# A change to a kernel

A Trainium2 kernel in Tile. Each change is traced through the code before it is run; then its result is given, and at the end why.

## The inputs

From the reference program:

~~~python
D_MODEL = 1024
BATCH = 1
SEQ = 512
DEPTH = 2
GRID_W = 64
CTX_LEN = 256
N_MIXERS = 2
N_ATTN_LAYERS = (DEPTH + N_MIXERS - 1) // N_MIXERS
N_RET_LAYERS = DEPTH // N_MIXERS
HEAD_DIM = 64
N_HEADS = D_MODEL // HEAD_DIM
N_KV_HEADS = N_HEADS // 4
GQA_GROUP = N_HEADS // N_KV_HEADS
WINDOW = 128
ATTN_BLOCK = 128
ATTN_PROJ = (N_HEADS + 2 * N_KV_HEADS) * HEAD_DIM
RET_HEADS = D_MODEL // 256
RET_QK_DIM = D_MODEL // RET_HEADS
RET_V_DIM = 2 * D_MODEL // RET_HEADS
RET_VWIDTH = 2 * D_MODEL
RET_CHUNK = 128
RET_PROJ = 2 * D_MODEL + 2 * RET_VWIDTH
D_FF = -(-8 * D_MODEL // (3 * 256)) * 256
ROPE_BASE = 10000.0
EPS = 1e-6
NEG_INF = -1e30
kernel_name = 'hybrid_swa_sink_retention_dit'
_drawn_inputs = setup_inputs
def setup_inputs(seed: int = 0) -> dict:
    key = jax.random.key(seed)
    ks = jax.random.split(key, 19)
    f32 = jnp.float32
    def nrm(k, shape, scale):
        return jax.random.normal(k, shape, f32) * scale
    gamma = 1.0 - 2.0 ** (-5.0 - np.arange(RET_HEADS))
    decay_init = jnp.asarray(np.log(gamma / (1.0 - gamma)), dtype=f32)
    return {
        'x': nrm(ks[0], (BATCH, SEQ, D_MODEL), 1.0),
        'c': nrm(ks[1], (BATCH, D_MODEL), 1.0),
        'ctx': nrm(ks[2], (BATCH, CTX_LEN, D_MODEL), 1.0),
        'c_ctx': nrm(ks[3], (D_MODEL,), 1.0),
        'ada_w': nrm(ks[4], (DEPTH, D_MODEL, 6 * D_MODEL), 0.5 * D_MODEL ** -0.5),
        'ada_b': nrm(ks[5], (DEPTH, 6 * D_MODEL), 0.02),
        'norm1_g': 1.0 + nrm(ks[6], (DEPTH, D_MODEL), 0.02),
        'norm2_g': 1.0 + nrm(ks[7], (DEPTH, D_MODEL), 0.02),
        'ffn_w_in': nrm(ks[8], (DEPTH, D_MODEL, 2 * D_FF), D_MODEL ** -0.5),
        'ffn_w_out': nrm(ks[9], (DEPTH, D_FF, D_MODEL), D_FF ** -0.5),
        'attn_w_qkv': nrm(ks[10], (N_ATTN_LAYERS, D_MODEL, ATTN_PROJ), D_MODEL ** -0.5),
        'attn_q_norm': 1.0 + nrm(ks[11], (N_ATTN_LAYERS, HEAD_DIM), 0.02),
        'attn_k_norm': 1.0 + nrm(ks[12], (N_ATTN_LAYERS, HEAD_DIM), 0.02),
        'attn_sink': nrm(ks[13], (N_ATTN_LAYERS, N_HEADS), 0.5),
        'attn_w_o': nrm(ks[14], (N_ATTN_LAYERS, N_HEADS * HEAD_DIM, D_MODEL), (N_HEADS * HEAD_DIM) ** -0.5),
        'ret_w_qkvg': nrm(ks[15], (N_RET_LAYERS, D_MODEL, RET_PROJ), D_MODEL ** -0.5),
        'ret_decay_logit': decay_init[None, None, :] + nrm(ks[16], (N_RET_LAYERS, 2, RET_HEADS), 0.01),
        'ret_gn_g': 1.0 + nrm(ks[17], (N_RET_LAYERS, RET_VWIDTH), 0.02),
        'ret_w_o': nrm(ks[18], (N_RET_LAYERS, RET_VWIDTH, D_MODEL), RET_VWIDTH ** -0.5),
    }
def setup_inputs(seed=0):
    import zlib
    import numpy as np
    out = dict(_drawn_inputs(seed))
    spreads = {}
    factors = {'norm1_g': 7.681,
     'norm2_g': 6.412,
     'attn_q_norm': 8.0,
     'attn_k_norm': 8.0,
     'attn_sink': 8.0,
     'ret_gn_g': 8.0}
    for name, (base, spread) in spreads.items():
        noise = np.random.default_rng([zlib.crc32(name.encode()), seed]).standard_normal(out[name].shape)
        drawn = base * np.exp(spread * noise) if base else spread * noise
        out[name] = jnp.asarray(drawn.astype(out[name].dtype))
    for name, factor in factors.items():
        out[name] = (out[name] * factor).astype(out[name].dtype)
    return out
~~~

## The kernel

This version passes the check below. Parts that the changes do not touch are left out, as marked.

~~~python
import math
from contextlib import ExitStack
import concourse.bass as bass
import concourse.tile as tile
from concourse import mybir
from concourse._compat import with_exitstack
F32 = mybir.dt.float32
F32R = mybir.dt.float32r
BF16 = mybir.dt.bfloat16
AF = mybir.ActivationFunctionType
ALU = mybir.AluOpType
P = 128
D = 1024
KT = D // P
SX = 512
SC = 256
HD = 64
NH = 16
NKV = 4
# ... lines 20 to 25 stand in the diff
WO_ADA = [(0, d) for d in range(8)]
SPLIT_AT = (2, 4)
HALVES = (slice(0, 256), slice(256, 512))
C_ADAB = 0
# ... lines 30 to 37 left out
N_SMALL = C_C + 16
NM = 7
# ... lines 40 to 46 stand in the diff
    NTOK = (SX, SC)
    grid = ctx.enter_context(tc.tile_pool(name="grid", bufs=1, side="right"))
    nc.vector.memset(grid.tile([P, 56], F32, name="off_grid"), 0.0)
    cp = ctx.enter_context(tc.tile_pool(name="cp", bufs=1, reuse_waits="tile"))
    rp = ctx.enter_context(tc.tile_pool(name="rp", bufs=1, reuse_waits="tile"))
    psJ = ctx.enter_context(tc.tile_pool(name="psJ", bufs=1, reuse_waits="tile", space=PSUM))
    def T(pool, cols, tag, bufs, dt=F32):
        return pool.tile([P, cols], dt, tag=tag, bufs=bufs, name=tag)
    def pj(n=512):
        return T(psJ, 512, "pj", 2)[:, :n]
# ... lines 57 to 60 left out
    ones = cp.tile([P, P], F32, name="ones_sb")
    nc.gpsimd.memset(ones, 1.0)
    eps = sm_t[:, C_EPS:C_EPS + 1]
# ... lines 64 to 69 stand in the diff
    nc.vector.tensor_scalar(qk_gain[:, 0:1], sm_t[:, C_QG:C_QG + 1], -0.25, None, op0=mult)
    nc.vector.tensor_scalar(qk_gain[:, 1:2], sm_t[:, C_KG:C_KG + 1], -2.0, None, op0=mult)
    nsink = cp.tile([P, NH], F32, name="nsink")
# ... lines 73 to 75 left out
    def after(ins, others):
        for o in others:
            tc.add_manual_dep(ins.ins, o.ins.name, order, reason="table set turn")
    def ln_exp_turn():
        pre = nc.scalar.preload_act_table_set("natural_log_exp_and_others")
        after(pre, turn["silu"])
        turn.update(pre=pre, lnexp=[], silu=[])
    def lnexp(*args, **kw):
        ins = nc.scalar.activation(*args, **kw)
# ... lines 85 to 88 left out
        ins = nc.scalar.activation(out_, in_, AF.Silu)
        after(ins, turn["silu"][:1] or turn["lnexp"])
        turn["silu"].append(ins)
    def fold_gain(l, s, which, d0=0, d1=8):
        g0 = (2 * l + which) * 8
        nc.vector.scalar_tensor_tensor(acol[l, s, which][:, d0:d1], mods[l, s][:, 3 * which + 1, d0:d1], 1.0,
                                       gm2[:, g0 + d0:g0 + d1], add, mult)
    wpos, wsel, ring = [0], [0], []
    def w_raw(pool=None, bufs=2):
        raw = T(pool or rp, 1024, "wraw", bufs)
        nc.sync.dma_start(raw, wst[wpos[0]])
        wpos[0] += 1
        return raw
    def w_parts(pool, own=2):
        bufs = own
        if ring:
            pool, bufs = ring[wsel[0] % len(ring)], 2
        elif wsel[0] % (2 + own) < 2:
            pool, bufs = rp, 2
        wsel[0] += 1
        return T(pool, 1024, "whi", bufs, F32R), T(pool, 1024, "wlo", bufs, F32R)
    def next_w(pool, own=2, raw=None, behind=(), late=()):
        raw = raw or w_raw()
        w = w_parts(pool, own)
        after(split(raw, *w, behind), late)
        return w
    def mm3(o, w, x, first, last):
        whi, wlo = w
        xhi, xlo = x
        nc.tensor.matmul(o, whi, xhi, start=first, stop=False)
        nc.tensor.matmul(o, wlo, xhi, start=False, stop=False)
        return nc.tensor.matmul(o, whi, xlo, start=False, stop=last)
# ... lines 121 to 123 left out
    def project_pair(ws, hs, os, between=None, at=2):
# ... lines 125 to 129 left out
    def split(t, hi, lo, behind=()):
        after(nc.scalar.copy(hi, t), behind)
        return nc.vector.tensor_tensor(lo, t, hi, op=sub)
    def load_stream(s, engines=(nc.sync, nc.sync)):
        res = []
# ... lines 135 to 148 left out
    def t_sq(n):
        return T(rp, 512, "sq", 2)[:, :n]
    def t_hn(n):
        return T(rp, 512, "hn", 2)[:, :n]
    def t_y(s):
        return T(rp, NTOK[s], f"y{s}", 1)
    def neg_half_rstd(y, z, tot, count, behind=()):
        after(lnexp(y, tot, AF.Ln, scale=1.0 / count, bias=eps), behind)
        lnexp(y, y, AF.Exp, scale=-0.5)
        ins = nc.scalar.activation(z, y, AF.Square, scale=0.5 / math.sqrt(count))
# ... lines 159 to 161 left out
    ssq = [None, None]
    def add_square(s, k, t, c=slice(None), eng=nc.vector, tmp=t_sq, fresh=True):
        if k == 0:
            if fresh:
                ssq[s] = t_y(s)
            return nc.scalar.activation(ssq[s][:, c], t[:, c], AF.Square)
        sq = tmp(NTOK[s])[:, c]
        ins = nc.scalar.activation(sq, t[:, c], AF.Square)
        eng.tensor_tensor(ssq[s][:, c], ssq[s][:, c], sq, op=add)
        return ins
    def rms(s, c=slice(None), bank=pj, behind=()):
        y = ssq[s][:, c]
        n = y.shape[1]
        tot = bank()[:, :n]
        after(nc.tensor.matmul(tot, ones, y, start=True, stop=True), behind)
        return neg_half_rstd(y, t_sq(n), tot, D)
    hpool = [None, None]
    def t_h(s):
        return T(hpool[s] or hpool[0], 512, ("h", "hc")[s], (16, 8)[s], F32R)
    def off_grid(pool, cols):
        nc.gpsimd.memset(T(pool, cols, "off%d" % cols, 1), 0.0)
    def h_tiles(s):
        hi = t_h(s)
# ... lines 185 to 187 left out
    def modulate(l, s, which, k, res, h, c=slice(None), t=None, behind=()):
# ... lines 189 to 192 left out
        hi, lo = h[0][:, c], h[1][:, c]
        b = mods[l, s][:, 3 * which, k:k + 1]
        nc.scalar.activation(hi, t, AF.Identity, bias=b)
# ... lines 196 to 202 left out
    def gated_add(s, l, part, d, o, res):
        return nc.vector.scalar_tensor_tensor(res[d], o, mods[l, s][:, part, d:d + 1], res[d], mult, add)
    def cond_rows(pool):
        cr = T(pool, 2048, "crow", 1)
        nc.sync.dma_start(cr, crow.broadcast_to([P, 2048]))
        for i in range(2):
            silu(cr[:, i * 1024:(i + 1) * 1024], cr[:, i * 1024:(i + 1) * 1024])
        return cr
    def ada_tile(l, part, d, streams, cr, behind, room):
        j = part * 8 + d
        w, res = T(room, 1024, "adaw", 1 if l else 3), []
# ... lines 214 to 221 left out
    A = ExitStack()
    psA = A.enter_context(tc.tile_pool(name="psA", bufs=1, reuse_waits="tile", space=PSUM))
    hpool[0] = A.enter_context(tc.tile_pool(name="hA", bufs=1, reuse_waits="tile", side="right"))
# ... lines 225 to 242 left out
    def ada_unit(u, w, bank=pT, ccol=ccol):
        part, d0 = u // 2, u % 2 * 4
# ... lines 245 to 249 left out
        rows = t_sq(P)
# ... lines 251 to 274 left out
        rows = t_sq(256)
# ... lines 276 to 281 left out
        bias = sm_t[:, C_ADAB:C_ADAB + 16].rearrange("p (f d) -> p f d", f=2)[:, :, 2 * q:2 * q + 2]
# ... lines 283 to 290 left out
    akv = AK.enter_context(tc.tile_pool(name="akv", bufs=1, reuse_waits="tile"))
    psS = ExitStack()
    ps_v = psS.enter_context(tc.tile_pool(name="psS", bufs=1, reuse_waits="tile", space=PSUM))
    St = ExitStack()
    st_p = St.enter_context(tc.tile_pool(name="st", bufs=1, reuse_waits="tile"))
    h = [[], []]
    raw = []
# ... lines 298 to 335 left out
    def squares0(s, ks=range(KT)):
# ... lines 337 to 342 left out
        rms(s, bank=pT)
    def hidden0(s, *ks, between=()):
        y, ts = ssq[s], []
# ... lines 346 to 359 left out
        ks = (2 * q, 2 * q + 1)
        turns = [(j, i, k) for k in ks for j in range(2) for i in range(2)] + [(j, 2, k) for j in range(2) for k in ks]
# ... lines 362 to 369 left out
        first = None
# ... lines 371 to 443 left out
        for i, (hi, lo) in enumerate(q0_rows):
# ... lines 445 to 460 left out
    ap = At.enter_context(tc.tile_pool(name="ap", bufs=1, reuse_waits="tile"))
    kx, kc = {}, {}
    off_grid(ap, 16)
    def key_parts(e, src, tag="k", bufs=8):
# ... lines 465 to 469 left out
        src = src[64 * e:64 * e + 64, :]
# ... lines 471 to 477 left out
    def make_q(j, rows=None):
# ... lines 479 to 567 left out
    psA2 = At.enter_context(tc.tile_pool(name="psA2", bufs=1, reuse_waits="tile", space=PSUM))
# ... lines 569 to 572 left out
    class Block:
# ... lines 574 to 636 left out
        def output(self):
# ... lines 638 to 640 left out
            for i, r in enumerate(self.factors if self.plain else ()):
                e, c = i % 2, slice(i // 2 * P, i // 2 * P + P)
                ins = nc.tensor.matmul(factor[64 * e:64 * e + 64, c], r.broadcast_to([P, 64]), ident, start=True, stop=True)
                tc.add_manual_dep(ins.ins, self.last.ins.name, run_dep, reason="value products in one run")
# ... lines 645 to 647 left out
            for ki, (t, tt) in enumerate(zip(self.keys, self.tt)):
                vg = vt[t][:, g * HD:(g + 1) * HD]
                f, l = ki == 0, ki == len(self.keys) - 1
                for e in range(2):
                    ins = nc.tensor.matmul(O[64 * e:64 * e + 64, :], vg, tt[:, 256 * e:256 * e + 256], start=f, stop=l)
                    if f:
                        tc.add_manual_dep(ins.ins, self.last.ins.name, run_dep, reason="value products in one run")
# ... lines 655 to 682 left out
    def splits_o(g, s, bp):
        def head(e):
            def go(behind):
                src = o_raw[g, s, bp][:, e * 256:e * 256 + 256]
                if o_t[s][2 * g + e] is None:
                    o_t[s][2 * g + e] = h_tiles(s)
                hi, lo = o_t[s][2 * g + e]
                cs = slice(bp * 256, bp * 256 + 256)
# ... lines 691 to 696 stand in the diff
    key_factor(2)
    for e in range(2):
# ... lines 699 to 701 left out
    t1 = cp.tile([P, 8], F32, name="lg_t1")
    t2 = cp.tile([P, 8], F32, name="lg_t2")
    t3 = cp.tile([P, 8], F32, name="lg_t3")
    after(nc.scalar.activation(t1, dec, AF.Abs), [turn["pre"], mask_end])
    lnexp(t1, t1, AF.Exp, scale=-1.0)
    nc.vector.tensor_scalar(t2, t1, 2.0, None, op0=add)
    nc.vector.reciprocal(t2, t2)
    nc.vector.tensor_tensor(t1, t1, t2, op=mult)
    nc.vector.tensor_tensor(t2, t1, t1, op=mult)
# ... lines 711 to 715 left out
    nc.vector.tensor_scalar(t1, dec, 0.0, None, op0=ALU.min)
# ... lines 717 to 727 left out
        ins = gated_add(1, 0, 2, d, o, cres)
# ... lines 729 to 732 left out
    late = [context[0], latent[0], context[1], latent[1], latent[2], latent[3]]
    parts_o = [p for sb in ((0, 0, 0), (0, 1, 0), (1, 1, 0), (2, 1, 0), (0, 0, 1), (1, 0, 0), (1, 0, 1),
                            (2, 0, 0), (2, 0, 1)) for p in splits_o(*sb)]
    PARTS_AT = {(2, 4): 2, (2, 5): 3, (3, 0): 3, (3, 1): 2, (3, 2): 2, (3, 3): 2, (3, 4): 2, (3, 5): 2}
    for g in range(NKV):
# ... lines 738 to 743 stand in the diff
                    piece()
            if (g, i) >= SPLIT_AT:
                first = len(parts_o) == 18
                for _ in range(PARTS_AT[g, i]):
                    parts_o.pop(0)([copy])
                if first:
                    wo0 = wpos[0]
                    cres = load_stream(1)
# ... lines 752 to 756 left out
    xr = load_stream(0)
    At.close()
    AK.close()
# ... lines 760 to 766 stand in the diff
    wsel[0] = 2
    ada_wo = [(part, d) for part in (3, 4) for d in range(4, KT)]
    for d4 in range(0, KT, 4):
        wpos[0] = wo0 + max(d4, 2)
        w = [next_w(wo_p) if d > 1 else wo_w[d] for d in range(d4, d4 + 4)]
        if d4 == 0:
            cr = cond_rows(wo_p)
# ... lines 774 to 788 left out
    def product(o, a, b, c0, first):
        for k in range(4):
            ws = slice(c0 + k * P, c0 + (k + 1) * P)
            (whi, wlo), (xhi, xlo) = (t[:, ws] for t in b), a(k)
            for i, (p, r) in enumerate(((whi, xhi), (wlo, xhi), (whi, xlo))):
                nc.tensor.matmul(o, p, r, start=first and k + i == 0, stop=k == 3 and i == 2,
                                 skip_group_check=not first)
    def quarter_sums(g, u, behind=(), later=()):
        l_, r_ = slice(0, 512), slice(512, 1024)
# ... lines 798 to 803 left out
    F = ExitStack()
    psF = F.enter_context(tc.tile_pool(name="psF", bufs=1, reuse_waits="tile", space=PSUM))
    Q = ExitStack()
    hq = Q.enter_context(tc.tile_pool(name="hq", bufs=1, reuse_waits="tile", side="right"))
    fp = F.enter_context(tc.tile_pool(name="fp", bufs=1, reuse_waits="tile"))
# ... lines 809 to 816 stand in the diff
        h1 = THIRDS[0]
        for k in range(KT):
            t, b, (hi, lo) = tm[k], mods[0, 0][:, 3, k:k + 1], A[k, 0]
            nc.vector.scalar_tensor_tensor(t[:, 0:SX], xr[k], acol[0, 0, 1][:, k:k + 1], ssq[0], mult, mult)
            ins = nc.scalar.activation(hi, t[:, h1], AF.Identity, bias=b)
            end = nc.vector.scalar_tensor_tensor(lo, t[:, h1], b, hi, add, sub)
# ... lines 823 to 825 left out
        rms(1, behind=behind)
# ... lines 827 to 837 left out
    park = T(fp, 2048, "crow", 1)
    def token_sums():
        h1, h2 = THIRDS
        for k in range(4):
# ... lines 842 to 851 stand in the diff
    def last_sum():
        for k in range(4):
            S[4, k] = parts(quarter())
            split(park[:, k * 384:(k + 1) * 384], *S[4, k])
# ... lines 856 to 873 stand in the diff
        return o
    def gate_half(w, i):
        t = t_hn(384)
# ... lines 877 to 889 stand in the diff
            t = t_sq(384)
            silu(t, X)
            finish_half(a, i, t, Y)
            if i == 0:
# ... lines 894 to 926 stand in the diff
        nc.vector.tensor_tensor(c11, c11, X, op=add)
# ... lines 928 to 989 stand in the diff
            more = T(fp, 2048, "crow", 1)
            w += [more[:, i * 512:(i + 1) * 512] for i in range(4)]
        for k in range(KT):
            nc.sync.dma_start(w[k], adaN[u, k // 2][:, k % 2 * 512:k % 2 * 512 + 512])
# ... lines 994 to 1044 stand in the diff
    qw = R.enter_context(tc.tile_pool(name="qw", bufs=1, reuse_waits="tile"))
    qa = R.enter_context(tc.tile_pool(name="qa", bufs=1, reuse_waits="tile"))
    qp = R.enter_context(tc.tile_pool(name="qp", bufs=1, reuse_waits="tile"))
    W4 = lambda n: T(psR, 512, n, 2)
# ... lines 1049 to 1058 stand in the diff
        nc.sync.dma_start(raw, wst[i])
        return raw
    def add_chunk(raw, i):
        nc.gpsimd.dma_start(raw, wst[i], accum_op=add)
    def split_chunk(raw, behind=()):
# ... lines 1064 to 1070 stand in the diff
        def of(n):
            if isinstance(n, int):
                return lambda k: [a[:, HALVES[n % 2 if n < 3 else n == 3]] for a in sums[2 * k + (n in (2, 3))]]
            return lambda k: first(4 * (n[1] == "2") + k, int(n[0]) - 1)
        return of
    def token_sums(hm, part, sh2, sums, behind=(), ops=(add, sub)):
        q1, q2 = HALVES
        shift = mods[1, 0][:, part]
        plus, minus = ops
        nc.vector.tensor_tensor(sh2[:, 0:4], shift[:, 0:4], shift[:, 4:8], op=plus)
        for k in range(4):
            t1, t2 = hm[k], hm[k + 4]
# ... lines 1083 to 1086 left out
            nc.vector.scalar_tensor_tensor(t2[:, q1], t2[:, q1], shift[:, k + 4:k + 5], t1[:, q1], add, minus)
            other_sums.append((t2, *sums[2 * k]))
        return mid
# ... lines 1090 to 1110 stand in the diff
        neg_half_rstd(ssq[1], t_sq(SC), ctx_sum[0], D, behind)
        h, last = norm_mod(1, 1, 0, cres)
        h_ctx.extend(h)
        return last
    def context_half(i):
        return lambda k: h_ctx[4 * i + k]
    def product_q(o, a, w, first):
        for k in range(4):
            xhi, xlo = a(k)
            for e in range(2):
                ws = slice(k * 256 + e * P, k * 256 + e * P + P)
# ... lines 1122 to 1125 left out
    def product_v(os, a, w, first, tiles=(0, 1), by_k=False):
# ... lines 1127 to 1134 left out
    def rope_pair(o, cos1, sin1, behind=()):
        res = []
# ... lines 1137 to 1145 left out
    def strips(hd, behind=()):
# ... lines 1147 to 1158 left out
        sums = []
# ... lines 1160 to 1173 left out
    def values_first(w, by_k=False):
        Y = [W4("Z"), W4("Z")]
        ins = product_v(Y, quarter_of("11"), w, True, by_k=by_k)
        vt = [T(rp, 512, "res", 12) for _ in range(4)]
        for t in range(2):
            nc.scalar.copy(vt[t], Y[t])
        return w, Y, vt, ins
    def context_values(w):
# ... lines 1182 to 1193 stand in the diff
        def other_values():
            b21 = [split_chunk(chunk(bv + i)) for i in (2, 3)]
            Xv = [W4("X"), W4("X")]
# ... lines 1197 to 1212 left out
        Y, X, kc = W4("Y"), W4("X"), W4("X")
# ... lines 1214 to 1238 left out
        w1 = split_chunk(r11)
        first = [] if hd else [last_split[0]]
        for ins in later:
# ... lines 1242 to 1288 left out
        gate = [T(qa, 512, "gate", 4) for _ in range(4)]
# ... lines 1290 to 1343 left out
        w1 = []
# ... lines 1345 to 1350 left out
        last = hd == RH - 1
# ... lines 1352 to 1365 left out
        lnexp(r, var, AF.Ln, bias=eps)
# ... lines 1367 to 1381 left out
        tps, turns = [], []
# ... lines 1383 to 1435 left out
        hM, hW, hX = (ctx.enter_context(tc.tile_pool(name=n, bufs=1, reuse_waits="tile", side="right"))
                      for n in ("hM", "hW", "hX"))
        ahead = []
        def first_weights(room, behind=()):
# ... lines 1440 to 1446 left out
        hm = [T(hM, 512, "hm", 8) for _ in range(KT)]
# ... lines 1448 to 1452 left out
        def second_norm(k, c, behind=()):
# ... lines 1454 to 1478 left out
        norm_end.append(rms(0, HALVES[0], behind=behind))
# ... lines 1480 to 1482 left out
    F = ExitStack()
    psF = F.enter_context(tc.tile_pool(name="psF", bufs=1, reuse_waits="tile", space=PSUM))
    fa = F.enter_context(tc.tile_pool(name="fa", bufs=1, reuse_waits="tile"))
    fp = F.enter_context(tc.tile_pool(name="fp", bufs=1, reuse_waits="tile"))
    ring += [rp, rp, hW, hW, fp, fp]
    wsel[0] = 4
# ... lines 1489 to 1492 left out
    def new_act():
        return T(fa, 512, "ax", 10, F32R), T(fa, 512, "ax", 10, F32R)
# ... lines 1495 to 1499 left out
        first_mult.append(nc.vector.tensor_tensor(t, t, uo, op=mult))
        first_end.append(split(t, *act))
        return act
    def first_two():
        banks = [(T(psF, 512, "X", 2), T(psF, 512, "Y", 2)) for _ in range(2)]
        for i in (1, 0):
            c = HALVES[i]
            for f, (go, uo) in enumerate(banks):
                project_pair(ahead[2 * f:2 * f + 2], half(i), (go[:, c], uo[:, c]), second_half if i > f else None, 5)
        return [finish(*b) for b in banks]
    def plain(w):
        go, uo = T(psF, 512, "X", 2), T(psF, 512, "Y", 2)
        for i, c in enumerate(HALVES):
            project(w[0], half(i), go[:, c])
            project(w[1], half(i), uo[:, c])
        return finish(go, uo)
    def seven(late=()):
# ... lines 1517 to 1525 left out
        X, Y, Z = (T(psF, 512, n, 2)[:, 0:SC] for n in "XYZ")
        t, up = t_hn(SX), t_sq(SX)
# ... lines 1528 to 1545 left out
        nc.vector.tensor_tensor(t, t, up, op=mult)
# ... lines 1547 to 1549 left out
    pending, copies, late = [], [], ()
    def act_parts(behind=()):
        ends = []
# ... lines 1553 to 1558 left out
    def output(acts, final):
        gsz = len(acts)
        nd = 1024 // (gsz * P)
        w, adds = [], []
        for d in range(KT):
            while len(w) * nd <= d:
                w.append(next_w(fp, 4, behind=ends if final and len(w) > 1 else copies[len(w):len(w) + 1]))
            wd = w[d // nd]
            o = pj()
            for k in range(gsz):
                c0 = k * nd * P + (d % nd) * P
                mm3(o, (wd[0][:, c0:c0 + P], wd[1][:, c0:c0 + P]), acts[k], k == 0, k == gsz - 1)
            ins = gated_add(0, 1, 5, d, o, xr)
            adds.append(ins)
            if len(first_adds) < 2:
                first_adds.append(ins)
                after(first_mult[2], [ins])
            if final:
                nc.sync.dma_start(out[:, d, :], xr[d])
        return adds[3:4]
    first = first_two()
    f, prev = 0, None
    for gsz in FFN_GROUPS:
        acts = []
# ... lines 1583 to 1594 left out
        prev = acts
    ends = act_parts()
# ... lines 1597 to 1600 left out
def _weight_stream(np, qkv, wo0, ffn_in, ffn_out, qkvg, wo1):
# ... lines 1602 to 1615 left out
    def ffn(w_in, w_out):
        def output(f0, gsz):
            nd = 1024 // (gsz * P)
            rows = w_out[f0 * P:(f0 + gsz) * P].reshape(gsz, P, D).transpose(1, 0, 2)
            for i in range(D // (nd * P)):
                ch.append(rows[:, :, i * nd * P:(i + 1) * nd * P].reshape(P, 1024))
        f0, prev = 0, None
        for gsz in FFN_GROUPS:
            for f in range(f0, f0 + gsz):
                ch.append(_cols(w_in, 128 * f, 128))
                ch.append(_cols(w_in, DFF + 128 * f, 128))
                if f == f0 and prev is not None:
                    output(*prev)
# ... lines 1629 to 1635 stand in the diff
        q = qkvg[:, 256 * hd:256 * hd + 256][:, perm].reshape(2, 4, P, 256).transpose(0, 2, 1, 3)
        ch += [k[0].reshape(P, 1024), k[1].reshape(P, 1024), q[0].reshape(P, 1024), q[1].reshape(P, 1024)]
# ... lines 1638 to 1640 left out
        rows = wo1[512 * hd:512 * hd + 512].reshape(4, P, D).transpose(1, 0, 2)
        for i in range(4):
# ... lines 1643 to 1648 stand in the diff
    pos = np.arange(SX)
    ar = ((pos // 64).astype(np.float32)[:, None] * inv).astype(np.float64)
# ... lines 1651 to 1653 left out
def _tables(np):
    f = np.float32
    consts = np.zeros((P, 256), f)
# ... lines 1657 to 1665 left out
    masks = np.concatenate([mz, mz, ml, mz, mr, mz, mz], 1).astype(f)
    cr, sr, cc, sc = _angles(np, 64)
    cos = np.concatenate([cr, cr, cc, cc], 1).T
    sin = np.concatenate([-sr, sr, -sc, sc], 1).T
    tabs0 = np.stack([np.concatenate([cos, cos]), np.concatenate([sin, sin])], 1)
    cr, sr, cc, sc = _angles(np, 256)
    tabs1 = np.stack([np.concatenate([cr, cc], 1).T, np.concatenate([sr, sc], 1).T], 1)
# ... lines 1673 to 1675 left out
    jtab = np.concatenate([j, np.maximum(dlt, 0), np.maximum(-dlt, 0),
                           (dlt >= 0).astype(f), (dlt <= 0).astype(f)], 1).astype(f)
    return consts, masks, np.ascontiguousarray(tabs0), np.ascontiguousarray(tabs1), jtab
def _layout(np, x, c, ctx, c_ctx, ada_w, ada_b, norm1_g, norm2_g, ffn_w_in, ffn_w_out, attn_w_qkv,
            attn_q_norm, attn_k_norm, attn_sink, attn_w_o, ret_w_qkvg, ret_decay_logit, ret_gn_g, ret_w_o):
    f = np.float32
    xT = np.ascontiguousarray(x[0].T.reshape(KT, P, SX).transpose(1, 0, 2))
    cT = np.ascontiguousarray(ctx[0].T.reshape(KT, P, SC).transpose(1, 0, 2))
    crow = np.concatenate([c[0], c_ctx])[None]
    small = np.zeros((P, N_SMALL), f)
# ... lines 1686 to 1696 left out
    consts, masks, tabs0, tabs1, jtab = _tables(np)
    adaN = np.ascontiguousarray(ada_w[0].reshape(4, 2, P, 12, 512).transpose(3, 0, 2, 1, 4).reshape(12, 4, P, D))
    adaQ = np.ascontiguousarray(ada_w[0, :, :2048].reshape(2, 4, P, 2, 4, 256).transpose(4, 3, 0, 2, 1, 5)
# ... lines 1700 to 1707 stand in the diff
    from concourse.bass_utils import run_bass_kernel_spmd
    nc = bacc.Bacc("TRN2", target_bir_lowering=False, num_devices=1)
    arrs = _layout(np, **{k: np.asarray(v) for k, v in inputs.items()})
    arrays, args = {}, []
    for name, a in arrs.items():
        arrays[f"in_{name}_dram"] = a
        args.append(nc.dram_tensor(f"in_{name}_dram", a.shape, mybir.dt.from_np(a.dtype),
                                   kind="ExternalInput").ap())
# ... lines 1716 to 1721 left out
~~~

## The check

Each version is built for the chip and then run in the instruction-level simulator with its race detector on. The run must end, and the outputs must be finite and agree with the reference within bounds. A version can fail by a data race, a semaphore race, a deadlock, NaN or inf, wrong values, a read of memory that it has not written, or a refusal by the build. The simulator fills memory that was never written with NaN and refuses most reads of bytes that still belong to an earlier tile. Tile gives a tile its slot at its first write; tiles of one tag take their slots in the order in which the code first writes them, while other ready work may be reordered; a deadlock over slots is found when the kernel is built.

## Change 1, to the kernel above

~~~diff
--- before.py
+++ after.py
@@ -20,6 +20,11 @@
 DFF = 2816
 FT = DFF // P
 FFN_GROUPS = (2, 4, 4, 4, 4, 4)
+PAIRS = FT // 2
+TURN = [p + PAIRS * j for p in range(PAIRS) for j in range(2)]
+GU_BATCH, GU_BATCHES = 5, 4
+ROW = 8192
+FO_BATCHES = (6, 5)
 RH = 4
 EPS = 1e-6
 UNITS = (4, 5, 8, 6)
@@ -40,7 +45,7 @@
 PRB = 9
 TTB = 8
 @with_exitstack
-def dit_kernel(ctx, tc, xT, cT, crow, small, consts, masks, tabs0, tabs1, jtab, adaQ, adaN, adaT, wst, out):
+def dit_kernel(ctx, tc, xT, cT, crow, small, consts, masks, tabs0, tabs1, jtab, adaQ, adaN, adaT, wst, wgu, wfo, out):
     nc = tc.nc
     mult, add, sub = ALU.mult, ALU.add, ALU.subtract
     PSUM = bass.MemoryType.PSUM
@@ -64,6 +69,7 @@
     mods = {(l, s): cp.tile([P, 6, 8], F32, name=f"mod{l}{s}") for l in range(2) for s in range(2)}
     acol = {(l, s, w): cp.tile([P, 8], F32, name=f"acol{l}{s}{w}")
             for l, s, w in ((0, 0, 0), (0, 1, 0), (0, 0, 1), (0, 1, 1), (1, 0, 0), (1, 1, 0), (1, 0, 1))}
+    ngate = cp.tile([P, 2, 8], F32, name="ngate")
     gm2 = cp.tile([P, 32], F32, name="gm2")
     nc.vector.tensor_scalar(gm2, sm_t[:, C_G:C_G + 32], -2.0, None, op0=mult)
     qk_gain = cp.tile([P, 2], F32, name="qk_gain")
@@ -691,6 +697,36 @@
                 split(src, hi[:, cs], lo[:, cs], behind)
             return go
         return [head(0), head(1)]
+    dp = ctx.enter_context(tc.tile_pool(name="dp", bufs=1, space=bass.MemoryType.DRAM))
+    flat = lambda t: t.rearrange("a p n -> (a p n)").rearrange("(x y) -> x y", y=2048)
+    gu_sum = [dp.tile([2, GU_BATCH, P, 512], F32, name=f"gu_sum{b}") for b in range(GU_BATCHES)]
+    fo_sum = [dp.tile([4, n, P, 512], F32, name=f"fo_sum{b}") for b, n in enumerate(FO_BATCHES)]
+    def sum_copy(dst, src, behind):
+        after(nc.sync.dma_start(flat(dst), flat(src)), [behind])
+    def sum_add(dst, src, behind):
+        after(nc.gpsimd.dma_start(flat(dst), flat(src), accum_op=add, max_dma_last_dim=ROW), [behind])
+    def gu_steps(b):
+        rows = slice(2 + b * GU_BATCH, 2 + (b + 1) * GU_BATCH)
+        t = gu_sum[b]
+        return [lambda a: sum_copy(t[0], wgu[0, rows], a), lambda a: sum_copy(t[1], wgu[2, rows], a),
+                lambda a: sum_add(t[0], wgu[2, rows], a), lambda a: sum_add(t[1], wgu[3, rows], a)]
+    def fo_steps(b):
+        rows = slice(sum(FO_BATCHES[:b]), sum(FO_BATCHES[:b + 1]))
+        t = fo_sum[b]
+        return [lambda a: sum_copy(t[3], wfo[0, rows], a), lambda a: sum_copy(t[2], wfo[2, rows], a),
+                lambda a: sum_add(t[3], wfo[2, rows], a), lambda a: sum_add(t[2], wfo[3, rows], a),
+                lambda a: sum_copy(t[0], t[3], a), lambda a: sum_add(t[0], wfo[3, rows], a),
+                lambda a: sum_copy(t[1], t[0], a), lambda a: sum_add(t[1], wfo[1, rows], a)]
+    sum_turns = {}
+    def spread(steps, turns):
+        for st, n in zip(steps, turns):
+            sum_turns.setdefault(n, []).append(st)
+    spread(gu_steps(0), (1, 2, 4, 5))
+    spread(gu_steps(1), (5, 6, 8, 9))
+    spread(gu_steps(2), (9, 10, 12, 13))
+    spread(gu_steps(3), (13, 14, 16, 17))
+    spread(fo_steps(0), (3, 7, 11, 15, 17, 19, 21, 23))
+    spread(fo_steps(1), range(102, 118, 2))
     for piece in make_q(1):
         piece()
     rope_key(kn[2])
@@ -738,6 +774,8 @@
         final = g == NKV - 1
         for i, (s, b) in enumerate((latent + context, latent + context, mixed, late)[g]):
             copy = attend(g, s, b)
+            for st in sum_turns.get(6 * g + i, ()):
+                st(copy)
             first_copy = first_copy if i else copy
             if not final and i in (1, 3):
                 for piece in make_q(2 * g + 2 + i // 3):
@@ -760,7 +798,6 @@
     PLAIN = 2
     WIDE = SX + SC
     THIRDS = (slice(0, 384), slice(384, WIDE))
-    ACT = 1600
     E = ExitStack()
     ep = E.enter_context(tc.tile_pool(name="ep", bufs=1, reuse_waits="tile"))
     wo_p = A.enter_context(tc.tile_pool(name="wo", bufs=1, reuse_waits="tile"))
@@ -809,8 +846,8 @@
     quarter = lambda: T(hq, 768, "aq", 20, F32R)
     parts = lambda t: (t[:, 0:384], t[:, 384:768])
     bank = lambda n: T(psF, 512, n, 2)[:, 0:384]
-    fp32 = [T(ep, ACT, "act", 5) for _ in range(4)]
-    tm = [fp32[k % 4][:, k // 4 * WIDE:(k // 4 + 1) * WIDE] for k in range(KT)]
+    op_t = lambda: T(ep, WIDE, "op", 10)
+    tm = [op_t() for _ in range(KT)]
     A = {(k, 0): parts(T(ep, 768, "aq", 8, F32R)) for k in range(KT)}
     A.update({(k, 1): parts(quarter()) for k in range(KT)})
     def latent_shape():
@@ -842,10 +879,10 @@
             t1, t2 = tm[k], tm[k + 4]
             for j in (k, k + 4):
                 nc.scalar.activation(tm[j][:, h1], tm[j][:, h1], AF.Identity, bias=mods[0, 0][:, 3, j:j + 1])
-            nc.vector.tensor_tensor(t2[:, h2], t1[:, h2], t2[:, h2], op=add)
+            nc.vector.tensor_tensor(t2[:, h2], t1[:, h2], t2[:, h2], op=sub)
             nc.vector.tensor_tensor(t1[:, h2], t1[:, h1], t1[:, h2], op=sub)
             nc.vector.tensor_tensor(t1[:, h1], t2[:, h2], t1[:, h1], op=sub)
-            nc.vector.tensor_tensor(park[:, k * 384:(k + 1) * 384], t2[:, h1], t1[:, h1], op=sub)
+            nc.vector.tensor_tensor(park[:, k * 384:(k + 1) * 384], t2[:, h1], t1[:, h1], op=add)
             for n, t in ((1, t2[:, h2]), (3, t1[:, h2]), (2, t1[:, h1])):
                 S[n, k] = parts(quarter())
                 split(t, *S[n, k])
@@ -856,18 +893,27 @@
     S = {}
     operand = {"11": lambda k: A[k, 0], "12": lambda k: A[k + 4, 0], "22": lambda k: A[k + 4, 1],
                **{n: (lambda k, n=n: S[n, k]) for n in (1, 2, 3, 4)}}
-    def new_act():
-        a = T(ep, ACT, "act", 5, F32R)
-        c0 = 2 * SX + 48 * (made[0] > 0)
-        made[0] = (made[0] + 1) % made[1]
-        return (a[:, 0:SX], a[:, SX:2 * SX]), (a[:, c0:c0 + SC], a[:, c0 + SC:c0 + 2 * SC])
-    made = [0, 0]
+    pairs, saved = [], [dp.tile([7, 2, P, 384], F32, name=f"saved{m}") for m in range(PAIRS // 2 + 1)]
+    def new_act(j):
+        if j == 0:
+            pairs.append((op_t(), op_t()))
+        return [t[:, j * 384:(j + 1) * 384] for t in pairs[-1]]
     def finish_half(a, i, t, up):
-        nc.vector.tensor_tensor(t, t, up, op=mult)
-        if i == 0:
-            return split(t, *(p[:, 0:384] for p in a[0]))
-        split(t[:, 0:P], *(p[:, 384:SX] for p in a[0]))
-        return split(t[:, P:384], *a[1])
+        return nc.vector.tensor_tensor(a[i], t, up, op=mult)
+    def pair_sums():
+        k = len(pairs) - 1
+        a, b = pairs[-1]
+        h1, h2 = THIRDS
+        c, d = op_t(), op_t()
+        nc.vector.tensor_tensor(b[:, h1], b[:, h1], b[:, h2], op=sub)
+        nc.vector.tensor_tensor(c[:, h1], b[:, h1], a[:, h1], op=sub)
+        nc.vector.scalar_tensor_tensor(d[:, h1], c[:, h1], -1.0, b[:, h2], mult, sub)
+        end = nc.vector.tensor_tensor(c[:, h2], a[:, h2], c[:, h1], op=add)
+        for i, t in enumerate((a, b, c)):
+            nc.gpsimd.dma_start(saved[k // 2][2 * i:2 * i + 2, k % 2].rearrange("a p n -> p a n"),
+                                t.rearrange("p (a n) -> p a n", a=2))
+        nc.gpsimd.dma_start(saved[k // 2][6, k % 2], d[:, h1])
+        return end
     def project_half(w, i, tag):
         o = bank(tag)
         project(w, [A[k, i] for k in range(KT)], o)
@@ -877,13 +923,13 @@
         silu(t, project_half(w, i, "X"))
         return t
     def plain(w, ts=()):
-        a = new_act()
+        a = new_act(1)
         ts = [*ts, *(gate_half(w[0], i) for i in range(len(ts), 2))]
         for i in range(2):
             finish_half(a, i, ts[i], project_half(w[1], i, "Y"))
-        return a
+        pair_sums()
     def first_two(w, w1):
-        a, ts = new_act(), []
+        a, ts = new_act(0), []
         for i in range(2):
             X, Y = bank("X"), bank("Y")
             project_pair(w, [A[k, i] for k in range(KT)], (X, Y), None if i else context_shape)
@@ -894,33 +940,43 @@
                 for shift in context_shifts:
                     after(shift, turn["silu"][-1:])
                 ts.append(gate_half(w1[0], 0))
-        return a, plain(w1, ts)
+        plain(w1, ts)
     def raw_turn():
         raws[0] += 1
-        return w_raw(None if raws[0] % 3 else fp, 2 if raws[0] % 3 else 1)
+        return T(rp if raws[0] % 3 else fp, 1024, "wraw", 2 if raws[0] % 3 else 1)
+    two = lambda t, n=2: t[:, 0:512 * n].rearrange("p (a n) -> p a n", a=n)
+    rows_of = lambda src: src.rearrange("a p n -> p a n")
+    def whole(i, pos):
+        raw = T(rp, 1024, "wraw", 2)
+        nc.sync.dma_start(two(raw), rows_of(wgu[2 * i:2 * i + 2, pos]))
+        return raw
     def ada_next(behind):
         if ada_q:
             ada_tile(*ada_q.pop(0), cr, [behind], fp)
-    def seven():
+    def seven(pos):
         g, u = raw_turn(), raw_turn()
+        t1 = op_t()[:, 0:512]
+        sums = gu_sum[(pos - 2) // GU_BATCH][:, (pos - 2) % GU_BATCH]
+        nc.sync.dma_start(two(g), rows_of(wgu[0:2, pos]))
+        nc.sync.dma_start(t1, sums[0])
+        nc.sync.dma_start(u[:, 512:1024], wgu[3, pos])
+        nc.sync.dma_start(u[:, 0:512], sums[1])
         l_, r_ = slice(0, 512), slice(512, 1024)
         b11 = w_parts(fp, 1)
         split(g, *b11)
-        t1 = T(fp, 512, "bhi", 1, F32R), T(fp, 512, "blo", 1, F32R)
-        nc.vector.tensor_tensor(g[:, l_], u[:, l_], g[:, l_], op=sub)
-        split(g[:, l_], *t1)
-        nc.vector.tensor_tensor(g[:, l_], u[:, r_], g[:, l_], op=sub)
-        nc.vector.tensor_tensor(g[:, r_], g[:, r_], g[:, l_], op=sub)
+        w1 = T(fp, 512, "bhi", 1, F32R), T(fp, 512, "blo", 1, F32R)
+        split(t1, *w1)
+        nc.vector.tensor_tensor(g[:, l_], t1, u[:, r_], op=add)
+        nc.vector.tensor_tensor(g[:, r_], g[:, r_], g[:, l_], op=add)
         b24 = w_parts(fp, 1)
         half = split(g, *b24)
-        nc.vector.tensor_tensor(u[:, l_], u[:, r_], u[:, l_], op=sub)
         b3 = w_parts(fp, 1)
         split(u, *b3)
         if cr:
             ada_next(half)
         X, Y, Z = bank("X"), bank("Y"), bank("Z")
         c11, c12, c22, c21 = t_hn(384), t_hn(384), t_sq(384), t_sq(384)
-        a = new_act()
+        a = new_act(pos % 2)
         product(Y, operand["11"], b11, 0, True)
         nc.scalar.copy(c11, Y)
         product(X, operand["12"], b11, 512, True)
@@ -928,62 +984,81 @@
         silu(c11, c11)
         product(Y, operand[2], b24, 0, False)
         nc.scalar.copy(c12, Y)
-        product(Z, operand[1], t1, 0, True)
+        product(Z, operand[1], w1, 0, True)
         nc.scalar.copy(c21, Z)
         product(Y, operand[3], b3, 0, False)
         nc.scalar.copy(c22, Y)
-        nc.vector.tensor_tensor(c22, c22, c21, op=add)
+        nc.vector.tensor_tensor(c22, c21, c22, op=sub)
         product(Z, operand[4], b3, 512, False)
-        nc.vector.tensor_tensor(c12, c12, Z, op=add)
+        nc.vector.tensor_tensor(c12, Z, c12, op=sub)
         finish_half(a, 0, c11, c12)
         product(Y, operand["22"], b24, 512, False)
         silu(c21, Y)
-        return a, finish_half(a, 1, c21, c22)
+        end = finish_half(a, 1, c21, c22)
+        return pair_sums() if pos % 2 else end
     streams = ((0, xr), (1, cres))
-    ctx_sum = []
-    def square_and_stats(s, d, t):
-        if s == 0:
-            add_square(s, d, t)
-            return
-        if d == 1:
-            ln_exp_turn()
-            rms(0)
-            ctx_sum.append(pj(SC))
-        for k in ((d - 2,) if 1 < d < KT - 1 else range(KT - 3, KT) if d == KT - 1 else ()):
-            sq = t_sq(SC)
-            nc.scalar.activation(sq, cres[k], AF.Square)
-            nc.tensor.matmul(ctx_sum[0], ones, sq, start=k == 0, stop=k == KT - 1, skip_group_check=True)
-    def spare_w(late=()):
-        raw, w = w_raw(), (T(fp, 1024, "wraw", 1, F32R), T(fp, 1024, "adaw", 1, F32R))
+    def spare_w(raw, late=()):
+        w = T(fp, 1024, "wraw", 1, F32R), T(fp, 1024, "adaw", 1, F32R)
         after(split(raw, *w), late)
         return w
-    def output(acts, final):
-        gsz = len(acts)
-        nd = 1024 // (gsz * P)
-        w = []
-        def one(s, res, d):
-            while len(w) * nd <= d:
-                w.append(spare_w() if final and len(w) == 2 else next_w(fp, 1, raw_turn()))
-            wd = w[d // nd]
-            o = bank("X" if final else "Z")[:, 0:SC] if s else pj()
-            for k in range(gsz):
-                c0 = k * nd * P + (d % nd) * P
-                mm3(o, (wd[0][:, c0:c0 + P], wd[1][:, c0:c0 + P]),
-                    acts[k][s], k == 0, k == gsz - 1)
-            ins = gated_add(s, 0, 5, d, o, res)
-            if cr and not final and s == 0 and d % 2:
-                ada_next(ins)
-            if final:
-                square_and_stats(s, d, res[d])
-        if final:
-            for st in streams:
-                for d in range(KT):
-                    one(*st, d)
+    T0, T1 = THIRDS
+    def fo_weights(kind, m, n):
+        raw = raw_turn()
+        if kind < 4:
+            src = wfo[kind, 2 * m:2 * m + n]
         else:
-            for d0 in range(0, KT, 2):
-                for st in streams:
-                    for d in (d0, d0 + 1):
-                        one(*st, d)
+            b = int(2 * m >= FO_BATCHES[0])
+            k0 = 2 * m - b * FO_BATCHES[0]
+            src = fo_sum[b][kind - 4, k0:k0 + n]
+        nc.sync.dma_start(two(raw, n), rows_of(src))
+        w = w_parts(fp, 1)
+        split(raw[:, 0:512 * n], *(t[:, 0:512 * n] for t in w))
+        return w
+    def fo_tokens(i, m, n):
+        raw = op_t()
+        nc.sync.dma_start(raw[:, 0:384 * n].rearrange("p (a n) -> p a n", a=n), rows_of(saved[m][i, 0:n]))
+        x = T(ep, WIDE, "aq", 8, F32R), T(ep, WIDE, "aq", 8, F32R)
+        split(raw[:, 0:384 * n], *(t[:, 0:384 * n] for t in x))
+        return x
+    def fo_product(o, i, kind, first, per_step=()):
+        for m in range((PAIRS + 1) // 2):
+            n = min(2, PAIRS - 2 * m)
+            x, w = fo_tokens(i, m, n), fo_weights(kind, m, n)
+            for j in range(n):
+                xs = [t[:, j * 384:(j + 1) * 384] for t in x]
+                for d in range(4):
+                    ws = slice(j * 512 + d * P, j * 512 + (d + 1) * P)
+                    for e, (p, r) in enumerate(((w[0], xs[0]), (w[1], xs[0]), (w[0], xs[1]))):
+                        ins = nc.tensor.matmul(o[d], p[:, ws], r, start=first and 2 * m + j + e == 0,
+                                               stop=2 * m + j == PAIRS - 1 and e == 2, skip_group_check=True)
+            for go in per_step[m:m + 1]:
+                go(ins)
+    def fo_add(o, d0, half, minus=False):
+        ends = []
+        for d in range(d0, d0 + 4):
+            for s, c, n in (((0, T0, 0),) if half == 0 else ((1, slice(0, SC), P), (0, slice(384, SX), 0))):
+                t = streams[s][1][d][:, c]
+                g = ngate[:, s, d:d + 1] if minus else mods[0, s][:, 5, d:d + 1]
+                src = o[d - d0][:, n:n + t.shape[1]]
+                ends.append(nc.vector.scalar_tensor_tensor(t, src, g, t, mult, add))
+        return ends
+    squares = [0, 0]
+    def add_squares(c, ds):
+        for d in ds:
+            new = squares[c == T0] == 0
+            squares[c == T0] = 1
+            cols = T0 if c == T0 else slice(384, SX)
+            if new:
+                nc.scalar.activation(ssq[0][:, cols], xr[d][:, cols], AF.Square)
+            else:
+                sq = t_sq(SX)[:, cols]
+                nc.scalar.activation(sq, xr[d][:, cols], AF.Square)
+                nc.vector.tensor_tensor(ssq[0][:, cols], ssq[0][:, cols], sq, op=add)
+    def context_squares(ds, first, last):
+        for d in ds:
+            sq = t_sq(SC)
+            nc.scalar.activation(sq, cres[d], AF.Square)
+            nc.tensor.matmul(ctx_sum[0], ones, sq, start=d == first, stop=d == last, skip_group_check=True)
     def unit(u):
         w = [T(hq, 768, "aq", 20)[:, 0:512] for _ in range(KT - 4 * (u == 11))]
         if u == 11:
@@ -994,51 +1069,90 @@
         return ada_unit(u, w, pj, columns)
     ada_both = [(1, part, d, (0, 1)) for part in (0, 1) for d in range(KT)]
     ada_one = [(1, part, d, (0,)) for part in (2, 3, 4, 5) for d in range(KT)]
-    ada_q = [t for i, both in enumerate(ada_both) for t in (both, *ada_one[2 * i:2 * i + 2])]
+    ada_q = [t for pair in zip(ada_both, ada_one) for t in pair] + ada_one[16:]
     wsel[0] = 0
     raws = [0]
-    made[:] = 0, FFN_GROUPS[0]
     cr = None
     last_shape, shape_end = latent_shape()
-    first = first_two([next_w(fp, 1), next_w(fp, 1)], [next_w(fp, 1, late=[shape_end]), spare_w([shape_end])])
+    first_two([next_w(fp, 1, whole(0, 0)), next_w(fp, 1, whole(1, 0))],
+              [next_w(fp, 1, whole(0, 1), late=[shape_end]), spare_w(whole(1, 1), [shape_end])])
     columns = cond_columns(hq)
     cond_silu(columns)
     ends = [unit(10), unit(11)]
     token_sums()
-    f, prev = 0, None
-    for gsz in FFN_GROUPS:
-        acts = []
-        made[:] = 0, gsz
-        for i in range(gsz):
-            if f < PLAIN:
-                acts.append(first[f])
-                if f == 1:
-                    ends.pop(0)()
-            else:
-                if f == PLAIN:
-                    last_sum()
-                a, end = seven()
-                acts.append(a)
-                if f == PLAIN:
-                    ends.pop(0)()
-                if f == 4:
-                    cr = cond_rows(fp)
-                if f > 3 and (i or f == 6):
-                    ada_next(end)
-            if i == 0 and prev is not None:
-                output(prev, False)
-            f += 1
-        prev = acts
-    assert not ada_q
+    ends.pop(0)()
+    for pos in range(2, FT):
+        if pos == 2:
+            last_sum()
+        end = seven(pos)
+        if pos == 2:
+            ends.pop(0)()
+            for s in range(2):
+                nc.vector.tensor_scalar(ngate[:, s], mods[0, s][:, 5], -1.0, None, op0=mult)
+        if pos == 4:
+            cr = cond_rows(fp)
+        for st in sum_turns.get(100 + pos, ()):
+            st(end)
+        if pos > 3 and pos % 6 != 5:
+            ada_next(end)
     Q.close()
     H = ExitStack()
     hpool[0] = H.enter_context(tc.tile_pool(name="hR", bufs=1, reuse_waits="tile", side="right"))
-    wsel[0] = 0
-    output(prev, True)
+    fo_y = [bank("Y"), bank("Y"), bank("Z"), bank("Z")]
+    fo_z = lambda: [bank("X"), bank("X"), pj(384), pj(384)]
+    ada_steps = [ada_next] * 3
+    fo_product(fo_y, 0, 0, True, ada_steps)
+    fo_add(fo_y, 0, 0)
+    z = fo_z()
+    fo_product(z, 1, 1, True, ada_steps)
+    fo_add(z, 0, 0)
+    fo_product(fo_y, 4, 4, False, ada_steps)
+    fo_add(fo_y, 4, 0, True)
+    z = fo_z()
+    fo_product(z, 2, 7, True, ada_steps + ada_steps[:1])
+    fo_add(z, 4, 1)
+    fo_product(fo_y, 6, 6, False, ada_steps)
+    assert not ada_q
+    fo_add(fo_y, 4, 1, True)
+    fo_add(fo_y, 0, 1)
+    fo_product(z, 5, 3, False)
+    fo_add(z, 4, 0)
+    h_rest = [(T(hpool[0], 512, "aq", 11, F32R), T(hpool[0], 512, "aq", 11, F32R)) for _ in range(4)]
+    h_first = [T(hpool[0], 512, "aq", 11, F32R) for _ in range(3)]
+    off_grid(hpool[0], 16)
+    h_first.insert(0, T(hpool[0], 512, "aq0", 1, F32R))
+    hm = [T(hpool[0], 512, "qk", 8) for _ in range(KT)]
+    def first_quarters(k, half):
+        if k < 4:
+            return h_first[k][:, 0:SC], h_first[k][:, SC:2 * SC]
+        return [a[:, HALVES[half]] for a in h_rest[k - 4]]
+    def latent_norm(half, ks, behind=()):
+        b, y, c = mods[1, 0], ssq[0], HALVES[half]
+        for k in ks:
+            t = hm[k][:, c]
+            after(nc.vector.scalar_tensor_tensor(t, xr[k][:, c], acol[1, 0, 0][:, k:k + 1], y[:, c], mult, mult), behind)
+            if k > 3 or half == 0:
+                hi, lo = first_quarters(k, half)
+                nc.scalar.activation(hi, t, AF.Identity, bias=b[:, 0, k:k + 1])
+                nc.vector.scalar_tensor_tensor(lo, t, b[:, 0, k:k + 1], hi, add, sub)
+    y = [bank("Y"), bank("Y"), bank("Z"), bank("Z")]
+    fo_product(y, 3, 5, True)
+    for l, s, w in ((1, 0, 0), (1, 1, 0), (1, 0, 1)):
+        fold_gain(l, s, w)
+    ln_exp_turn()
+    ssq[0] = t_y(0)
+    add_squares(T0, range(KT))
+    rms(0, HALVES[0])
+    latent_norm(0, range(KT))
+    add_squares(T1, range(4, KT))
+    ctx_sum = [pj(SC)]
+    context_squares(range(4, KT), 4, 3)
+    fo_add(y, 0, 1)
+    context_squares(range(4), 4, 3)
+    add_squares(T1, range(4))
+    rms(0, HALVES[1])
     F.close()
     E.close()
-    for l, s, w in ((1, 0, 0), (1, 1, 0), (1, 0, 1)):
-        fold_gain(l, s, w)
     R = ExitStack()
     hS = H.enter_context(tc.tile_pool(name="hS", bufs=1, reuse_waits="tile", side="right"))
     psR = R.enter_context(tc.tile_pool(name="psR", bufs=1, reuse_waits="tile", space=PSUM))
@@ -1049,10 +1163,6 @@
     hpool[1] = qp
     off_grid(qp, 48)
     h_sum = [(T(hS, 512, "sA", 16, F32R), T(hS, 512, "sA", 16, F32R)) for _ in range(KT)]
-    h_rest = [(T(hpool[0], 512, "aq", 11, F32R), T(hpool[0], 512, "aq", 11, F32R)) for _ in range(4)]
-    h_first = [T(hpool[0], 512, "aq", 11, F32R) for _ in range(3)]
-    off_grid(hpool[0], 16)
-    h_first.insert(0, T(hpool[0], 512, "aq0", 1, F32R))
     chunk_base = wpos[0]
     def chunk(i, own=False):
         raw = T(qw, 1024, "wx", 4) if own else T(rp, 1024, "wraw", 2)
@@ -1064,7 +1174,7 @@
         w = w_parts(hpool[0])
         last_split[0] = split(raw, *w, behind)
         return w
-    last_split, rope_end, rope_sum, hm, other_sums = [None], [None], [None], [], []
+    last_split, rope_end, rope_sum, other_sums = [None], [None], [None], []
     def t_qk(dt=F32R):
         return T(hpool[0], 512, "qk", 8, dt)
     def operands(first, sums):
@@ -1090,21 +1200,7 @@
     def other_parts():
         while other_sums:
             split(*other_sums.pop(0))
-    def first_quarters(k, half):
-        if k < 4:
-            return h_first[k][:, 0:SC], h_first[k][:, SC:2 * SC]
-        return [a[:, HALVES[half]] for a in h_rest[k - 4]]
     quarter_of = operands(first_quarters, h_sum)
-    def latent_norm(ks, behind=()):
-        b, y = mods[1, 0], ssq[0]
-        for k in ks:
-            hm.append(t_qk(F32))
-            t = hm[k]
-            after(nc.vector.scalar_tensor_tensor(t, xr[k], acol[1, 0, 0][:, k:k + 1], y, mult, mult), behind)
-            c = HALVES[0] if k < 4 else slice(0, SX)
-            hi, lo = first_quarters(k, 0) if k < 4 else h_rest[k - 4]
-            nc.scalar.activation(hi, t[:, c], AF.Identity, bias=b[:, 0, k:k + 1])
-            nc.vector.scalar_tensor_tensor(lo, t[:, c], b[:, 0, k:k + 1], hi, add, sub)
     h_ctx = []
     def context_norm(behind):
         ssq[1] = t_y(1)
@@ -1182,12 +1278,11 @@
         c = [pj(), pj()]
         product_v(c, context_half(0), w, True)
         return c
-    latent_norm(range(2))
     wsel[0] = 2
     b11 = first_weights_v(0)
-    latent_norm(range(2, KT), [last_split[0]])
     b11, Yv, vt, ins = values_first(b11, True)
-    normed = context_norm([ins])
+    normed = context_norm([])
+    latent_norm(1, range(KT))
     for hd in range(RH):
         bq = chunk_base + 16 * hd
         bv, bg = bq + 4, bq + 8
@@ -1629,7 +1724,6 @@
             prev = (f0, gsz)
             f0 += gsz
         output(*prev)
-    ffn(ffn_in[0], ffn_out[0])
     perm = np.concatenate([np.arange(0, 64), np.arange(128, 192), np.arange(64, 128), np.arange(192, 256)])
     for hd in range(RH):
         k = qkvg[:, 1024 + 256 * hd:1280 + 256 * hd][:, perm].reshape(2, 4, P, 256).transpose(0, 2, 1, 3)
@@ -1643,6 +1737,12 @@
             ch.append(rows[:, :, 256 * i:256 * i + 256].reshape(P, 1024))
     ffn(ffn_in[1], ffn_out[1])
     return np.ascontiguousarray(np.stack(ch))
+def _quarters(np, w_in, w_out):
+    gate, up = (w_in[:, i * DFF:(i + 1) * DFF].reshape(2, 4, P, FT, P).transpose(0, 3, 2, 1, 4).reshape(2, FT, P, 512)
+                for i in range(2))
+    wgu = np.ascontiguousarray(np.concatenate([gate, up])[:, TURN])
+    wfo = w_out.reshape(2, PAIRS, P, 2, 512).transpose(3, 0, 1, 2, 4).reshape(4, PAIRS, P, 512)
+    return wgu, np.ascontiguousarray(wfo)
 def _angles(np, head_dim):
     ax = head_dim // 2
     inv = (np.float32(10000.0) ** (-np.arange(0, ax, 2, dtype=np.float32) / np.float32(ax))).astype(np.float32)
@@ -1700,8 +1800,9 @@
                                 .reshape(4, 2, 2, P, D))
     adaT = np.ascontiguousarray(ada_w.transpose(0, 2, 1).reshape(2, 48, P, D))
     wst = _weight_stream(np, attn_w_qkv[0], attn_w_o[0], ffn_w_in, ffn_w_out, ret_w_qkvg[0], ret_w_o[0])
+    wgu, wfo = _quarters(np, ffn_w_in[0], ffn_w_out[0])
     return dict(xT=xT, cT=cT, crow=crow, small=small, consts=consts, masks=masks, tabs0=tabs0, tabs1=tabs1,
-                jtab=jtab, adaQ=adaQ, adaN=adaN, adaT=adaT, wst=wst)
+                jtab=jtab, adaQ=adaQ, adaN=adaN, adaT=adaT, wst=wst, wgu=wgu, wfo=wfo)
 def kernel(**inputs):
     import numpy as np
     import concourse.bacc as bacc
~~~

### Trace

1. The hunks in diff order:
   - Constants PAIRS=11, TURN, GU_BATCH 5 x 4, FO_BATCHES (6, 5), and new arguments `wgu`, `wfo`.
   - `ngate` in cp, 64 B per partition.
   - DRAM pool `dp` with `gu_sum` and `fo_sum`, filled by sync copies and gpsimd accumulating DMAs at attention turns.
   - Tag "act" (5 x 1600) becomes "op" (10 x 768).
   - Signs in `token_sums`; `new_act`, `pair_sums`, `saved`.
   - `seven(pos)` takes sums from DRAM.
   - The output projection becomes seven quarter products.
   - Norms and `hm`/`h_first` move ahead of `F.close()`.
   - `ffn(ffn_in[0]...)` leaves `wst`; `_quarters` is added.

2. Layout. Gate and up are reshaped to (K half, tile, P, 512), so `wgu` 0..3 are B11, B21, B12, B22. TURN gives f = 0, 11, 1, 12, ..., 10, 21. `two(...)` with `rows_of(wgu[0:2, pos])` puts K half 0 on the left and half 1 on the right, in k-tile order, as `project` expects. `wfo` is transposed to (N half, K half, ...): 0=B11, 1=B21, 2=B12, 3=B22.

3. Are the signs in `seven` consistent, given that one `token_sums` line kept `op=sub`?
   - Tokens: S1=A21-A22, S3=A11-A21, S2=S1-A11, S4=A12+S2.
   - Weights: T1=B11+B12 (`sums[0]`), T3=B12+B22 (`sums[1]`), T2=T1+B22, T4=B21+T2.
   - c12 = S1T1+S4B22-(A11B11+S2T2). S1T1-S2T2-A11B11 is A11B12-S2B22. Adding S4B22 leaves A11B12+A12B22, which is right.
   - c22 = S1T1-(A11B11+S2T2+S3T3) = A21B12+A22B22.
   - Last Y = S1T1-C22+A22T4 = A21B11+A22B21.

   All four quarters are correct.

4. Output algebra. `pair_sums`: b[h1]=A21-A22, c[h1]=S2, d=-S2-A22=A11-A21=S3, c[h2]=A12+S2=S4. Saved rows are A11, A12, S1, A22, S2, S4, S3. `fo_sum` rows are 0=T2, 1=T4, 2=T3, 3=T1, read as kinds 4..7. The calls are (0,0), (1,1), (4,4), (2,7), (6,6), (5,3), (3,5). They give C11=M1+A12B21, C12=-(M1+S2T2)+S1T1+S4B22, C22=S1T1-(M1+S2T2+S3T3), and C21 the bracket plus A22T4. The `minus` flag stands on exactly the two negated adds. In token half 1, columns 0:128 are latent 384:512 and 128:384 are context, matching `n` of 0 and P.

5. Indices. `gu_sum[(pos-2)//5]`: pos 2 gives (0,0), pos 11 gives (1,4), pos 21 gives (3,4). `saved` has 6 tiles. Pair 10 writes `saved[5][.., 0]`, and m=5 with n=1 reads only that. `fo_weights` at m=2 reads batch 0 rows 4:6; m=3 reads batch 1 rows 0:2; m=5 reads row 4. Flat views have 160 or 192 rows of 2048 fp32. That is 8192 B per row, within the 2048-element limit the Trainium skill's DMA page gives for the accumulate unit.

6. Are the sums complete before use? Turns 1..17 carry all 16 gate/up steps. Batch 0 of fo uses turns 3..23, and batch 1 uses pos 2,4,...,16. Each accumulate follows its copy in code. The DMA page warns that an accumulate beside another access of the same bytes loses data, and that queue order does not help. These are Tile tiles, so copy to add to read are tracked RAW/WAW dependencies with completion waits; the manual edge is only extra. `saved` is likewise written on gpsimd and read on sync through a tracked tile.

7. Can "op" deadlock? `tm` holds 8 slots and the first pair 2, while `plain` calls `pair_sums`, needing slots 11 and 12 before `token_sums` in code. Their release needs `token_sums`. That touches tm, quarters and park, and nothing from c or d. Units 10 and 11 need "sq", which `finish_half` releases without c, and pj, which does not depend on c. `token_sums` is other ready work, so after k=0 tm[0] and tm[4] free two slots and c and d proceed. Later `seven(pos)` holds t1, the pair, and c, d: at most 5 plus draining stores. No cycle.

8. PSUM. psF X, Y, Z at 2 each plus pj 2 is eight banks. `fo_y` takes Y,Y,Z,Z and z takes X,X,pj,pj. Start is true only at m=j=e=0, once per bank, so each quarter sits alone in its bank and clears no other group. `first=False` adds onto set bits, and the DVE reads between leave the bits alone, as the PSUM page says. `ctx_sum` starts at d=4 and stops at d=3, beside one pj for `rms`: two slots.

9. Ada count. Inside `seven`, `cr` is set for pos 5..21: 17. The loop calls pos 4..21 except 5, 11, 17: 15. `fo_product` steps give 3+3+3+4+3=16. The sum is 48 = 16+32, so the assertion holds and `fold_gain` sees complete mods.

10. Norm order. T0 squares follow every half-0 add, including (4,0) after product (5,3). `rms` on 0:256 overwrites only those columns of ssq. The 384:512 squares for d 4..7 follow both half-1 adds of those rows; d 0..3 follow the last add. `rms(0, HALVES[1])` then covers 256:384 from T0 and 384:512 from T1. `latent_norm(1)` writes hm's second half and the h_rest second half before quarter "22" and the sums. "11" reads only first-half tiles. `ngate` is written after both `ends` closers.

11. `wpos`: the wo loop leaves wo0+8, and the FFN no longer calls `w_raw()`, matching the removed stream rows, so `chunk_base` is right. Space: ep drops from 32000 to 30720 B for the tag and cp grows 64 B. Pool hR was already open beside E and F; its new early tiles take about 40 KiB after hq's 62464 B closed.

12. New operands: DVE reads one PSUM and one SBUF tensor, gpsimd touches only SBUF and DRAM, and transfers stay fp32. Lines 214 to 221 of `ada_tile` are left out, and builder support for `max_dma_last_dim` is not shown. No printed line yields a fault. The riskiest new access is the pair of c and d slots in `pair_sums`, closed by `token_sums` depending on neither; next are the DRAM accumulates, closed by tile tracking. The forecast is a pass.

Verdict before the run: it passes the check (chance of passing: 76 in 100).

### Result

The version passed the check.

## Why change 1 passed

A near version produced NaN or inf:

~~~text
NonfiniteError: fo_sum1_1180 has 131072 nan elements, 100%
~~~

From that version to this one:

~~~diff
--- before.py
+++ after.py
@@ -727,4 +727,5 @@
     spread(gu_steps(3), (13, 14, 16, 17))
     spread(fo_steps(0), (3, 7, 11, 15, 17, 19, 21, 23))
+    spread(fo_steps(1), range(102, 118, 2))
     for piece in make_q(1):
         piece()
@@ -1091,4 +1092,6 @@
         if pos == 4:
             cr = cond_rows(fp)
+        for st in sum_turns.get(100 + pos, ()):
+            st(end)
         if pos > 3 and pos % 6 != 5:
             ada_next(end)
~~~

The easiest place to break is the second batch of output-weight sums. `fo_sum` is plain DRAM, and only the closures from `fo_steps` fill it. Batch 0 is registered on attention turns. Batch 1 is registered by `spread(fo_steps(1), range(102, 118, 2))`, keys that `sum_turns.get(6 * g + i, ())` never looks up. They run only through `for st in sum_turns.get(100 + pos, ())`, at `pos` 2, 4, ..., 16: eight keys for eight steps.

The near version lacks both the registration and the loop, so nothing wrote `fo_sum[1]`. Its message reports 131072 elements, all NaN. That is 2 x 128 x 512, exactly what one `fo_weights` load with `n` = 2 reads. The first such load is likely m=3 of `fo_product(fo_y, 4, 4, False, ada_steps)`, where `2 * m` = 6 selects batch 1 at `k0` = 0.

Here all eight steps stand in the code before that product. Each sum is copied before it is accumulated, and T1 is complete before it is copied on to T2, then T2 to T4. Tile, which tracks read-after-write and write-after-write between accesses, orders copy, accumulate and load. The simulator fills unwritten memory with NaN, so it exposed the missing producer. The rule is the code's own: each DRAM sum read needs its registered steps executed first.

On a chip. No chip run of this version is shown, and a pass in the simulator leaves that open.

The trace in hindsight. Step 6 decided it: it counted batch 1's steps at `pos` 2 to 16 and tied copy, accumulate and read by tile tracking.

Step 1 is false in "gpsimd accumulating DMAs at attention turns": batch 1's eight steps run in the FFN loop, as step 6 later states.

Step 3 is false in "one `token_sums` line kept `op=sub`": two did, those for `t1[:, h2]` and `t1[:, h1]`. Its algebra uses both correctly.

Recounted and sound: 17+15+16 = 48 ada tiles, 32000 to 30720 B, and 160 or 192 flat rows.

The pass settles the builder's acceptance of `max_dma_last_dim` and the slot question of step 7, which leaned on left-out unit code. It also covers step 12's unseen `ada_tile` lines as far as the simulator checks.

To carry over. When a change precomputes operands into DRAM through steps queued under turn numbers, check for every batch that its keys are both registered and looked up, and that all its steps run before the first load of that batch.
